# A change to a kernel

A Trainium2 kernel in Tile. Each change is traced through the code before it is run; then its result is given, and at the end why.

## The inputs

From the reference program:

~~~python
D_MODEL = 1024
BATCH = 1
SEQ = 512
DEPTH = 1
N_MIXERS = 4
QBLOCK = 128
NORM_EPS = 1e-6
NEG_BIG = -1e30
F32 = jnp.float32
DA_HEADS = 8
DA_HEAD_DIM = 64
DA_IN_WIDTH = 3 * DA_HEADS * 2 * DA_HEAD_DIM
NSA_HEADS = 16
NSA_KV_GROUPS = 2
NSA_HEAD_DIM = 64
NSA_QBLOCK = 64
CMP_BLOCK = 32
CMP_STRIDE = 16
CMP_HIDDEN = 256
SEL_BLOCK = 64
N_SELECT = 8
WINDOW = 512
NSA_IN_WIDTH = NSA_HEADS * NSA_HEAD_DIM + 6 * NSA_KV_GROUPS * NSA_HEAD_DIM + 3 * NSA_HEADS
GDN_HEADS = 8
GDN_HEAD_DIM = 128
GDN_CHUNK = 64
GDN_IN_WIDTH = 4 * GDN_HEADS * GDN_HEAD_DIM + 2 * GDN_HEADS
CONV_WIDTH = 4
LRU_WIDTH = D_MODEL
LRU_BLOCKS = 4
LRU_C = 8.0
N_GROUPS = 4
EXPERTS_PER_GROUP = 4
N_EXPERTS = N_GROUPS * EXPERTS_PER_GROUP
TOP_K_IN_GROUP = 2
D_EXPERT = 512
CTX_LEN = 256
GRID_W = 64
F_WIDTH = D_MODEL // 2
F_GROUPS = 4
F_GROUP_DIM = F_WIDTH // F_GROUPS
HEAD_DIM = 64
NA_WIDTH = D_MODEL - F_WIDTH
NA_HEADS = NA_WIDTH // HEAD_DIM
MIX_WIDTH = F_WIDTH + NA_WIDTH
WIN_ROWS_MAX = 8
def setup_inputs(seed=0):
    out = dict(first_inputs(seed))
    for name, value in second_inputs(seed + 1).items():
        if name != "x":
            out[name + "_2"] = value
    return out
def setup_inputs(seed=0):
    import zlib
    import numpy as np
    out = dict(_drawn_inputs(seed))
    spreads = {}
    factors = {'norm_ffn': 2.993,
     'da_q_norm': 4.668,
     'da_k_norm': 3.983,
     'da_lambda_q1': 2.874,
     'da_lambda_k2': 7.724,
     'da_subln': 3.412,
     'moe_b_group': 4.564,
     'moe_b_router': 8.0,
     'ctx_2': 2.855,
     'norm_g_2': 7.559,
     'b_ada_2': 3.702,
     'q_norm_g_2': 8.0,
     'k_norm_g_2': 8.0,
     'rel_bias_2': 40.174}
    for name, (base, spread) in spreads.items():
        noise = np.random.default_rng([zlib.crc32(name.encode()), seed]).standard_normal(out[name].shape)
        drawn = base * np.exp(spread * noise) if base else spread * noise
        out[name] = jnp.asarray(drawn.astype(out[name].dtype))
    for name, factor in factors.items():
        out[name] = (out[name] * factor).astype(out[name].dtype)
    return out
~~~

## The kernel

This version passes the check below. Parts that the changes do not touch are left out, as marked.

~~~python
import math
from contextlib import ExitStack
import numpy as np
import concourse.bass as bass
import concourse.tile as tile
from concourse import mybir
from concourse._compat import with_exitstack
F16 = mybir.dt.float16
F32 = mybir.dt.float32
I32 = mybir.dt.int32
AF = mybir.ActivationFunctionType
ALU = mybir.AluOpType
AX = mybir.AxisListType
PSUM = bass.MemoryType.PSUM
DRAM = bass.MemoryType.DRAM
P = 128
T = 512
D = 1024
NT = 4
KD = 8
EPS = 1e-6
NEG = -1e30
SW = 256.0
NE = 16
CAP = 96
NHALF = 257
def _table(items):
    t, n = {}, 0
    for name, w in items:
        t[name] = (n, n + w)
        n += w
    return t, n
COLS, NSMALL = _table((("qg", 1), ("kg", 1), ("subln", 1), ("q2g", 1), ("k2g", 1), ("g2", 8), ("cx", 8), ("cc", 8),
                       ("bada", 24), ("lam", 256), ("rb", 20), ("wr", 160), ("gffn", 8)))
CC, NCST = _table((("ident", 128), ("tri", 128), ("iota", CAP), ("g16", NE), ("e96", NE), ("sel", 2),
# ... lines 36 to 39 left out
    def put(name, a):
        c[:, CC[name][0]:CC[name][1]] = np.broadcast_to(np.asarray(a, np.float32), (P, CC[name][1] - CC[name][0]))
# ... lines 42 to 76 left out
def _window(rel):
    q = np.arange(P)
    k = np.arange(256)
    dr = k[None, :] % 8 - q[:, None] % 8 + 7
    dc = np.clip(k[None, :] // 8 - 8 - q[:, None] // 8, -15, 15) + 15
    return rel[:, dr, dc].transpose(1, 0, 2).reshape(P, 8 * 256)
@with_exitstack
def block_kernel(ctx: ExitStack, tc: tile.TileContext, a, out, dbg=None):
    nc = tc.nc
    const = ctx.enter_context(tc.tile_pool(name="const", bufs=1))
    big = ctx.enter_context(tc.tile_pool(name="big", bufs=1))
    wk = ctx.enter_context(tc.tile_pool(name="wk", bufs=1))
    tiny = ctx.enter_context(tc.tile_pool(name="tiny", bufs=3))
    psm = ctx.enter_context(tc.tile_pool(name="psm", bufs=3, space=PSUM))
    pst = ctx.enter_context(tc.tile_pool(name="pst", bufs=2, space=PSUM))
    pss = ctx.enter_context(tc.tile_pool(name="pss", bufs=3, space=PSUM))
    dram = ctx.enter_context(tc.tile_pool(name="dram", bufs=1, space=DRAM))
    def bank(kind, name):
        return {"mm": psm, "tp": pst, "sc": pss}[kind].tile([P, 512], F32, tag=kind, name=name)
    def slot(name):
        return big.tile([P, 4096], F32, tag="slot", bufs=9, name=name)
    def xslot(name):
        return slot(name)
    def w4(name, dt=F32):
        t = wk.tile([P, D], F32, tag="w4", bufs=5, name=name)
        return t if dt == F32 else t.bitcast(dt)
    def w2(name):
        return wk.tile([P, 512], F32, tag="w2", bufs=6, name=name)
    def sqt(name):
        return wk.tile([P, 512], F32, tag="sq", bufs=2, name=name)
    def h15(name):
        return wk.tile([P, 768], F16, tag="h15", bufs=5, name=name)
    def mm(o, lhsT, rhs, start, stop):
        nc.tensor.matmul(o, lhsT=lhsT, rhs=rhs, start=start, stop=stop)
    def mm3(o, lh, ll, rh, rl, first, last):
        mm(o, lh, rh, first, False)
        mm(o, lh, rl, False, False)
        mm(o, ll, rh, False, last)
    def stt(o, in0, sc, in1, op0=ALU.mult, op1=ALU.add):
        return nc.vector.scalar_tensor_tensor(o, in0, sc, in1, op0=op0, op1=op1)
    def hilo(h, l, src, scale=1.0):
        nc.scalar.activation(h, src, AF.Copy, scale=scale)
        if isinstance(scale, float) and scale == 1.0:
            return nc.vector.tensor_tensor(l, src, h, op=ALU.subtract)
        return stt(l, src, scale, h, op1=ALU.subtract)
    x_in = xslot("x_in").rearrange("p (t d) -> p t d", t=NT)
    cst = const.tile([P, NCST], F32, name="cst")
    gmixB = w4("gmixB")
    sm = const.tile([P, NSMALL], F32, name="sm")
    def S(name, i=0, n=1):
        lo = COLS[name][0]
        return sm[:, lo + i:lo + i + n]
    def K(name, i=0, n=None):
        lo, hi = CC[name]
        return cst[:, lo + i:(hi if n is None else lo + i + n)]
    ident = K("ident")
    mhalf = const.tile([P, 8], F32, name="mhalf")
    nc.gpsimd.memset(mhalf, -0.5)
    def load(src, name, width=4096, parts=1, q=None, between=()):
        t = slot(name)
        v = t[:, :width].rearrange("p (k n) -> p k n", k=src.shape[1])
        n = src.shape[1] // parts
        for i in range(parts):
            (q or nc.sync).dma_start(v[:, i * n:(i + 1) * n], src[:, i * n:(i + 1) * n])
            if i < len(between):
                between[i]()
        return t
    def cols(w, c):
        return w[:, c * 512:(c + 1) * 512].rearrange("(k p) n -> p k n", p=P)
    def rsqrt(ss, n, mult, eps, name):
        u = tiny.tile([P, n], F32, tag=f"rs{n}", name=name + "u")
        nc.vector.tensor_scalar(u, ss, mult, eps, op0=ALU.mult, op1=ALU.add)
        r = tiny.tile([P, n], F32, tag=f"rr{n}", name=name + "r")
        nc.gpsimd.tensor_tensor(r, u, mhalf[:, :n], op=ALU.pow)
        return r
    def row_rstd(src, name):
        ss = tiny.tile([P, 1], F32, tag="ss", name=name + "ss")
        junk = sqt(name + "j").bitcast(F16)
        nc.scalar.activation(junk, src, AF.Square, accum_out=ss)
        return rsqrt(ss, 1, 1.0 / D, EPS, name)
    def transpose_to(o, in_, n=P):
        nc.tensor.transpose(o, in_, ident[:n, :n])
    def flip_half(src, h, l, t, nm, scale, g):
        pt = bank("tp", f"{nm}{t}{g}")
        for k in range(4):
            transpose_to(pt[:, k * P:(k + 1) * P], src[:, (g * 4 + k) * P:(g * 4 + k + 1) * P])
        o = (slice(None), slice(g * 4, g * 4 + 4), slice(t * P, (t + 1) * P))
        hilo(h[o], l[o], pt.rearrange("p (k t) -> p k t", k=4), scale)
    def flip_rows(src, h, l, t, nm, scale):
        for g in range(2):
            flip_half(src, h, l, t, nm, scale, g)
    class Fill:
        def __init__(self, gen, total):
            self.gen, self.total, self.done, self.live = gen, total, 0, True
        def step(self, n=1):
            for _ in range(n):
                if self.live:
                    try:
                        next(self.gen)
                        self.done += 1
                    except StopIteration:
                        self.live = False
        def upto(self, frac):
            while self.live and self.done < frac * self.total:
                self.step()
        def drain(self):
            while self.live:
                self.step()
    def run_all(*gens):
        for g in gens:
            for _ in g:
                pass
    class Weights:
        def __init__(self, src, name, scale=SW, parts=1, pieces=4, width=4096, dst=None, q=None, between=(), pool=()):
            self.pool = pool
            self.r = load(src, name, width, parts, q, between)
            self.s = dst
            self.name, self.scale, self.pieces, self.width, self.i = name, scale, pieces, width, 0
        def piece(self, n=1):
            for _ in range(n):
# ... lines 197 to 202 left out
                h, l, r = self.s[:, 0, c], self.s[:, 1, c], self.r[:, c]
                if self.i in self.pool:
                    nc.scalar.activation(r, r, AF.Copy, scale=self.scale)
                    nc.scalar.activation(h, r, AF.Copy)
                    nc.gpsimd.tensor_tensor(l, r, h, op=ALU.subtract)
                else:
                    hilo(h, l, r, self.scale)
                self.i += 1
        @property
        def w(self):
            self.piece(self.pieces)
            v = self.s.rearrange("p v (k n) -> p v k n", n=512)
            return v[:, 0], v[:, 1]
    DQ = 1.0 / (64.0 * SW)
    def heads_norm(ps, o, name, desc):
        sq = sqt(name + "sq")
        nc.scalar.activation(sq, ps, AF.Square)
        ss = tiny.tile([P, 8], F32, tag="ss8", name=name + "ss8")
        nc.vector.reduce_sum(ss, sq.rearrange("p (h d) -> p h d", d=64), axis=AX.X)
        r = rsqrt(ss, 8, 1.0 / 64, EPS / (desc * desc), name)
        return lambda: nc.vector.tensor_tensor(o.rearrange("p (h d) -> p h d", d=64), ps.rearrange("p (h d) -> p h d", d=64),
                                               r[:, :, None].to_broadcast([P, 8, 64]), op=ALU.mult)
    def pairs_T(nats, gain, th, tl, name):
        n = len(nats) * P
        for j in range(4):
            pt = bank("tp", f"{name}p{j}")
            for t, nat in enumerate(nats):
                transpose_to(pt[:, t * P:(t + 1) * P], nat[:, j * P:(j + 1) * P])
            hilo(th[:, j, :n], tl[:, j, :n], pt[:, :n], gain(j))
            yield
    def project(ah, al, t, w, name, kk=range(KD), every=KD, dense=False, then=()):
        ps = bank("sc" if dense and (t + dense) % 2 == 0 else "mm", name)
        s = slice(t * P, (t + 1) * P)
        for i, k in enumerate(kk):
            mm3(ps, ah[:, k, s], al[:, k, s], w[0][:, k, :], w[1][:, k, :], k == kk[0], k == kk[-1])
            if i % every == every - 1 and k != kk[-1]:
                yield
                while then:
                    then.pop()()
        return ps
    def proj_heads(ah, al, n, w, gain, th, tl, desc, nm, nxt, every, late, done=None, dense=False, pop=1):
        nats = []
        scale = []
        for t in range(n):
            if t % 2 == 0:
                pair = w4(f"{nm}nat{t}")
            nat = pair[:, (t % 2) * 512:(t % 2) * 512 + 512]
            ps = done[t] if done else (yield from project(ah, al, t, w.w, f"{nm}{t}", every=every, dense=dense, then=scale))
            while scale:
                scale.pop()()
# ... lines 253 to 261 left out
    def proj_plain(ah, al, n, w, evac, nm, nxt, every, late, dense=False):
        for t in range(n):
            ps = yield from project(ah, al, t, w.w, f"{nm}{t}", every=every, dense=dense)
            if t == 0 and late:
                yield from late.pop()
            evac(t, ps)
            if nxt:
                nxt.piece(-(-4 // n))
            yield
    hT = slot("hT").bitcast(F16).rearrange("p (v k t) -> p v k t", v=2, k=KD)
    hTh, hTl = hT[:, 0], hT[:, 1]
    W = {}
    start = ExitStack()
    start.enter_context(tc.manual_schedule())
    def load_x(t):
        nc.sync.dma_start(x_in[:, t, :], a["x"][t * P:(t + 1) * P, :])
# ... lines 278 to 280 left out
    load_x(1)
    W["q0"] = Weights(cols(a["da_w_in"], 0), "wq0", parts=4, between=[lambda: load_x(2), lambda: load_x(3)])
    nc.sync.dma_start(sm, a["small"])
    W["k0"] = Weights(cols(a["da_w_in"], 2), "wk0")
    q0ps = {}
    def x_scale(t):
        rs0[t] = row_rstd(x_in[:, t, :], f"n{t}")
    def x_norm(t):
        stt(x_in[:, t, :], x_in[:, t, :], rs0[t], gmixB, op1=ALU.mult)
    def x_flip(t, g):
        flip_half(x_in[:, t, :], hTh, hTl, t, "hp", 64.0, g)
    def q0_part(t, p):
        if p == 0:
            q0ps[t] = bank("sc" if t == 3 else "mm", f"q0{t}")
        w = W["q0"].s.rearrange("p v (k n) -> p v k n", n=512)
        ts = slice(t * P, (t + 1) * P)
        for k in (2 * p, 2 * p + 1):
            mm3(q0ps[t], hTh[:, k, ts], hTl[:, k, ts], w[:, 0, k, :], w[:, 1, k, :], k == 0, k == KD - 1)
    def x_half(t):
        x_flip(t, 0)
        x_flip(t, 1)
# ... lines 302 to 330 left out
    lp = const.tile([P, 2], F32, name="lp")
# ... lines 332 to 335 left out
    csil = const.tile([P, KD, 32], F32, name="csil")
# ... lines 337 to 339 left out
    le = const.tile([P, 2], F32, name="le")
    nc.scalar.activation(le, lp, AF.Exp)
    lam = const.tile([P, 1], F32, name="lam")
    lt = const.tile([P, 1], F32, name="lt")
    nc.vector.tensor_sub(lt, le[:, 0:1], le[:, 1:2])
    nc.vector.tensor_scalar(lam, lt, 0.2, -1.0, op0=ALU.add, op1=ALU.mult)
    gq = const.tile([P, 8], F32, name="gq")
    gk = const.tile([P, 8], F32, name="gk")
    nc.vector.tensor_scalar(gq, K("gqs"), S("qg"), None, op0=ALU.mult)
    nc.vector.tensor_scalar(gk, K("gks"), S("kg"), None, op0=ALU.mult)
    g2 = const.tile([P, 2], F32, name="g2s")
    nc.vector.tensor_scalar_mul(g2, S("q2g", 0, 2), 16.0)
    wog = const.tile([P, 1], F32, name="wog")
    nc.vector.tensor_scalar_mul(wog, S("subln"), 0.8 * SW)
    tri = const.tile([P, P], F16, name="tri")
    nc.vector.tensor_copy(tri, K("tri"))
    ones = const.tile([P, P], F16, name="ones")
    nc.gpsimd.memset(ones, 1.0)
    misc = const.tile([P, 1152], F32, tag="misc", name="misc_a")
# ... lines 359 to 364 left out
    QK = [None, None]
    def proj_qkv(hf, every, nxt):
        late = []
        qk = QK[hf]
        vh, vl = vx[:, hf, 0], vx[:, hf, 1]
        W[f"v{hf}"] = Weights(cols(a["da_w_in"], 4 + hf), f"wv{hf}")
        yield from proj_heads(hTh, hTl, NT, W[f"q{hf}"], lambda j: gq[:, hf * 4 + j:hf * 4 + j + 1], qk[:, 0], qk[:, 1], DQ,
                              f"q{hf}", W[f"k{hf}"], every, late, None if hf else q0ps, not hf)
        if hf == 0:
            W["q1"] = Weights(cols(a["da_w_in"], 1), "wq1")
        yield from proj_heads(hTh, hTl, NT, W[f"k{hf}"], lambda j: gk[:, hf * 4 + j:hf * 4 + j + 1], qk[:, 2], qk[:, 3], DQ,
                              f"k{hf}", W[f"v{hf}"], every, late, None, 0 if hf else 2)
        if hf == 0:
            W["k1"] = Weights(cols(a["da_w_in"], 3), "wk1")
        def evac(t, ps):
            hilo(vh[:, t, :], vl[:, t, :], ps, 1.0 / SW)
        yield from proj_plain(hTh, hTl, NT, W[f"v{hf}"], evac, f"v{hf}", nxt, every, late, not hf)
    def qkslot(hf):
        QK[hf] = slot(f"qk{hf}").bitcast(F16).rearrange("p (v j t) -> p v j t", v=4, j=4)
    def attention(hf, fill, last=None):
# ... lines 385 to 390 left out
        def scores(h, i):
            n = P * (i + 1)
            nm = f"{hf * 4 + h}{i}"
            pscs = [bank("sc", f"s{nm}{c}") for c in range(2)]
            for step in range(3):
                for c in range(2):
                    r = slice(c * 64, c * 64 + 64)
                    A = (qh, qh, ql)[step]
                    B = (kh, kl, kh)[step]
                    mm(pscs[c][:, :n], A[r, h, i * P:(i + 1) * P], B[r, h, :n], step == 0, step == 2)
            st[h, i] = pscs
        def soft1(h, i):
# ... lines 403 to 406 left out
            if i == 0:
                sums_h[h] = tiny.tile([P, 2, 4], F32, tag="sums", name="sums" + nm)
            sums = sums_h[h]
            pex = []
            for c, ps in enumerate(st[h, i]):
                z = w2(f"z{nm}{c}")
                mx = tiny.tile([P, 1], F32, tag="mx", name=f"mx{nm}{c}")
                nc.vector.tensor_tensor_reduce(out=z[:, :n], in0=ps[:, :n], in1=master[:, 384 - P * i:],
                                               scale=1.0, scalar=-3e38, op0=ALU.add, op1=ALU.max, accum_out=mx)
                nmx = tiny.tile([P, 1], F32, tag="nmx", name=f"nmx{nm}{c}")
# ... lines 417 to 420 left out
        def soft2(h, i):
            n = P * (i + 1)
            nm = f"{hf * 4 + h}{i}"
            pex, sums = st[h, i], sums_h[h]
            rho = tiny.tile([P, 1], F32, tag="rho", name="rho" + nm)
            nc.vector.reciprocal(rho, sums[:, 1, i:i + 1])
            nc.vector.tensor_scalar(rho, rho, sums[:, 0, i:i + 1], lam, op0=ALU.mult, op1=ALU.mult)
            stt(pex[0][:, :n], pex[1][:, :n], rho, pex[0][:, :n])
            st[h, i] = pex[0]
        def flip(h, i):
            n = P * (i + 1)
            nm = f"{hf * 4 + h}{i}"
            pd = st[h, i]
            pt = bank("tp", "pt" + nm)
            for b in range(i + 1):
                transpose_to(pt[:, b * P:(b + 1) * P], pd[:, b * P:(b + 1) * P])
            pth, ptl = h15("pth" + nm), h15("ptl" + nm)
            hilo(pth[:, :n], ptl[:, :n], pt[:, :n], 256.0)
            st[h, i] = (pth, ptl)
        def values(h, i):
            if i == 0:
                pos[h] = bank("mm", f"o{hf * 4 + h}")
            pth, ptl = st.pop((h, i))
            hs = slice(h * P, (h + 1) * P)
            for b in range(i + 1):
                bs = slice(b * P, (b + 1) * P)
                mm3(pos[h][:, i * P:(i + 1) * P], pth[:, bs], ptl[:, bs], vh[:, b, hs], vl[:, b, hs], b == 0, b == i)
        def norm_o(h):
            head = hf * 4 + h
            po = pos[h]
            sq = sqt(f"osq{head}")
            nc.scalar.activation(sq, po, AF.Square)
            ss = tiny.tile([P, 4], F32, tag="oss", name=f"oss{head}")
            nc.vector.reduce_sum(ss, sq.rearrange("p (h d) -> p h d", d=P), axis=AX.X)
            ep = tiny.tile([P, 4], F32, tag="oep", name=f"oep{head}")
            s0 = sums_h[h][:, 0, :]
            stt(ep, s0, EPS * 128.0 * 16384.0 ** 2, s0, op1=ALU.mult)
            nc.vector.tensor_tensor(ss, ss, ep, op=ALU.add)
            r = rsqrt(ss, 4, 65536.0 / (128.0 * 16384.0 ** 2), 0.0, f"or{head}")
            pos[h] = (po, r)
        def scale_o(h):
            head = hf * 4 + h
            po, r = pos[h]
            on = w2(f"on{head}")
            nc.vector.tensor_tensor(on.rearrange("p (h d) -> p h d", d=P), po.rearrange("p (h d) -> p h d", d=P),
                                    r[:, :, None].to_broadcast([P, 4, P]), op=ALU.mult)
            pos[h] = on
        def flip_o(h):
            head = hf * 4 + h
            on = pos.pop(h)
            pt = bank("tp", f"ot{head}")
            for i in range(NT):
                transpose_to(pt[:, i * P:(i + 1) * P], on[:, i * P:(i + 1) * P])
            hilo(oTh[:, head, :].rearrange("p (c r) -> p c r", r=8), oTl[:, head, :].rearrange("p (c r) -> p c r", r=8),
                 pt.rearrange("p (r c) -> p c r", r=8))
        n = len(steps)
        for s in range(n + 4):
            if s < n:
                scores(*steps[s])
            fill.upto((s + 0.4) / (n + 1))
            if s < n:
                soft1(*steps[s])
            if 1 <= s <= n:
                flip(*steps[s - 1])
            if s >= 2 and (s - 2) % 4 == 3 and s - 2 < n:
                norm_o(steps[s - 2][0])
            fill.upto((s + 0.8) / (n + 1))
            if s < n:
                soft2(*steps[s])
            if s >= 3 and (s - 3) % 4 == 3 and s - 3 < n:
                scale_o(steps[s - 3][0])
            if 1 <= s <= n:
                values(*steps[s - 1])
            if last and s > n:
                last(s - n - 1)
            if s >= 4 and (s - 4) % 4 == 3 and s - 4 < n:
                flip_o(steps[s - 4][0])
        fill.drain()
    mod = const.tile([P, 24, 2], F32, name="mod")
    aff = const.tile([P, 2, KD], F32, name="aff")
    def modulation(n):
        r = load(cols(a["w_ada"], n), f"ada{n}").rearrange("p (k n) -> p k n", k=KD)
        yield
        ps = bank("sc", f"adap{n}")
        for k in range(KD):
            j = k % 4
            mm(ps[32 * j:32 * j + 32, :], csil[:, k, :], r[:, k, :], k < 4, k >= 4)
        yield
        ar = sqt(f"ar{n}")
        nc.scalar.activation(ar, ps, AF.Copy)
        yield
        mp = bank("sc", f"modp{n}")
        for q in range(4):
            mm(mp[:, q * 2:q * 2 + 2], ar[:, q * P:(q + 1) * P], K("sel"), True, True)
        nc.vector.tensor_tensor(mod[:, n * 4:n * 4 + 4, :], mp[:, :8].rearrange("p (n v) -> p n v", v=2),
                                S("bada", n * 4, 4)[:, :, None].to_broadcast([P, 4, 2]), op=ALU.add)
        yield
    def modulated():
        ada = {n: modulation(n) for n in range(6)}
        order = (2, 3, 0, 1, 4, 5)
        for n in order[:2]:
            next(ada[n])
        for i in range(6):
            yield from ada[order[i]]
            if i + 2 < 6:
                next(ada[order[i + 2]])
            if i == 3:
                for v in range(2):
                    stt(aff[:, v, :], mod[:, 8:16, v], 1.0, S("g2", 0, 8), op0=ALU.add, op1=ALU.mult)
    qkslot(0)
    side = Fill(modulated(), 18)
    for i, _ in enumerate(proj_qkv(0, 2, None)):
        side.upto((i - 8) / 36)
    side.drain()
    qkslot(1)
    oT = slot("oT").bitcast(F16).rearrange("p (v k t) -> p v k t", v=2, k=KD)
    oTh, oTl = oT[:, 0], oT[:, 1]
    W["q1"].piece(4)
    attention(0, Fill(proj_qkv(1, 2, None), 56))
    D2 = 1.0 / (16.0 * SW)
    ws = []
    XP = slot("XP").rearrange("p (t d) -> p t d", t=NT)
    yps = {}
    def out_part(t, c, half, kk):
        if kk[0] == 0:
            yps[t, c] = bank("sc" if half and c else "mm", f"y{half}{t}{c}")
        s = slice(t * P, (t + 1) * P)
        wh, wl = (v.rearrange("p (k c) n -> p k c n", c=2) for v in ws[half].w)
        for k in kk:
            mm3(yps[t, c], oTh[:, half * 4 + k, s], oTl[:, half * 4 + k, s], wh[:, k, c, :], wl[:, k, c, :], k == 0, k == 3)
    def out_add(t, c):
        cs = slice(c * 512, (c + 1) * 512)
        stt(XP[:, t, cs], yps[t, c], 1.0 / (64.0 * SW), XP[:, t, cs])
    def out_rows(t, c, half):
        out_part(t, c, half, [0, 1])
        if half == 0:
            yield
        out_part(t, c, half, [2, 3])
        out_add(t, c)
        yield
    def spread(col, o, nm):
        for c in range(2):
            ps = bank("mm", f"{nm}{c}")
            for q in range(4):
                mm(ps[:, q * P:(q + 1) * P], col(c * 4 + q).to_broadcast([P, P]), ident, True, True)
            nc.scalar.activation(o[:, c * 512:(c + 1) * 512], ps, AF.Copy)
            yield
    def wout(i):
        return Weights(a["da_w_out"][i * 512:(i + 1) * 512].rearrange("(k p) n -> p k n", p=P), f"wo{i}", wog, pool=range(4) if i else ())
    EW = []
    POOLED = {(0, 0): range(4), (0, 1): range(4), (0, 2): range(4)}
    def ahead(limit, q=None):
        while len(EW) < 3 * NE and sum(w.i < w.pieces for w in EW) < limit:
            e, j = divmod(len(EW), 3)
            nm = ("w_gate", "w_up", "w_down")[j]
            EW.append(Weights(a[nm][e].rearrange("(k p) n -> p k n", p=P), f"{nm}{e}", dst=sdown if j == 2 and e < NE - 2 else None, q=q, pool=POOLED.get((e, j), ())))
    def behind():
        xp = a["x"].rearrange("(r c) d -> c r d", r=8)
        for t in range(NT):
            nc.sync.dma_start(XP[:, t, :], xp[16 * t:16 * t + 16])
        ws.append(wout(1))
        for i in range(8):
            yield from out_rows(i // 2, i % 2, 0)
            if i >= 4:
                ws[1].piece(1)
    ws.append(wout(0))
    ws[0].piece(4)
    sdown = slot("sdown").bitcast(F16).rearrange("p (v n) -> p v n", v=2)
    def split(i, n=1):
        for i in range(i, i + n):
            EW[i // 4].piece()
    def early(i):
        if i == 0:
            ahead(3)
        split((0, 2, 4)[i], (2, 2, 1)[i])
        if i < 2:
            out_part(i, 0, 1, [0, 1, 2])
            out_part(i, 1, 1, [0, 1, 2])
    attention(1, Fill(behind(), 16), early)
    gainB = w4("gainB")
    nc.gpsimd.dma_start(gainB, a["norm_ffn"].partition_broadcast(P))
    nc.gpsimd.tensor_scalar(gainB, gainB, 64.0, None, op0=ALU.mult)
    XSh = const.tile([P, NT * D], F16, tag="late", name="XSh").rearrange("p (t d) -> p t d", t=NT)
    XS = [[XSh[:, t, :], w2(f"XSl{t}").bitcast(F16)] for t in range(NT)]
    y_d = dram.tile([NE * CAP, D], F32, name="y_d")
    lgp = bank("mm", "lgp")
    xTs = {}
    rs = {}
    def row_norm(t):
        rs[t] = row_rstd(XP[:, t, :], f"m{t}")
    def scaled_rows(t):
        xs = w4(f"xs{t}")
        stt(xs, XP[:, t, :], rs[t], gainB, op1=ALU.mult)
        nc.scalar.activation(XS[t][0], xs, AF.Copy)
        nc.gpsimd.tensor_tensor(XS[t][1], xs, XS[t][0], op=ALU.subtract)
    def flip_x(t, g):
        if g == 0:
            xTs[t] = w4(f"xT{t}").rearrange("p (k t) -> p k t", k=KD)
        pt = bank("tp", f"xTp{t}{g}")
        for k in range(4):
            transpose_to(pt[:, k * P:(k + 1) * P], XP[:, t, (g * 4 + k) * P:(g * 4 + k + 1) * P])
        o, i = xTs[t][:, g * 4:g * 4 + 4, :], pt.rearrange("p (k t) -> p k t", k=4)
        if g == 0:
            nc.scalar.activation(o, i, AF.Copy)
        else:
            nc.vector.tensor_copy(o, i)
    lgq = {}
    def last_logits():
        lgq[0] = bank("tp", "lgq")
        return lgq[0][:, :20]
    def logits(t):
        o = lgp[:, t * 20:(t + 1) * 20] if t < NT - 1 else last_logits()
        for k in range(KD):
            mm(o, xTs[t][:, k, :], wrg[:, k, :], k == 0, k == KD - 1)
    route = ExitStack()
    route.enter_context(tc.manual_schedule())
    def out_rest(t, c):
        out_part(t, c, 1, [3] if t < 2 else range(4))
        out_add(t, c)
    for t in range(NT - 1):
        split((5, 6, 7)[t], (1, 0, 1)[t])
        out_rest(t, 0)
        if t > 0:
            flip_x(t - 1, 0)
            flip_x(t - 1, 1)
        split((6, 9, 8)[t], (0, 0, 1)[t])
        out_rest(t, 1)
        row_norm(t)
        if t > 0:
            scaled_rows(t - 1)
            logits(t - 1)
        split(6, t == 1)
        ahead(3 if t < 2 else 4)
    if dbg == "x1":
        out_rest(3, 0)
        out_rest(3, 1)
        for t in range(NT):
            nc.sync.dma_start(out[t * P:(t + 1) * P, :], XP[:, t, :])
        return
    mk = const.tile([P, 1152], F32, tag="misc", name="misc_m")
    off = [0]
    def t3(shape, dt=F32):
        n = int(np.prod(shape))
        v = mk[:, off[0]:off[0] + n]
        off[0] += n
        if dt != F32:
            v = v.bitcast(dt)[:, :n]
        if len(shape) > 1:
            names = "abcd"[:len(shape)]
            v = v.rearrange(f"p ({' '.join(names)}) -> p {' '.join(names)}", **{c: s for c, s in zip(names, shape)})
        return v
    lg = t3([4, 20])
    def biased(t):
        stt(lg[:, t, :], lgp[:, t * 20:(t + 1) * 20] if t < NT - 1 else lgq[0][:, :20], rs[t], S("rb", 0, 20))
    out_rest(3, 0)
    flip_x(2, 0)
    flip_x(2, 1)
    scaled_rows(2)
    for t in range(2):
        biased(t)
    out_rest(3, 1)
    row_norm(3)
    logits(2)
    flip_x(3, 0)
    flip_x(3, 1)
    scaled_rows(3)
    biased(2)
    logits(3)
    biased(3)
    ahead(5)
    def first_max(v, n, oh, op=ALU.is_equal):
        m = t3([4])
        nc.vector.reduce_max(m, v, axis=AX.X)
        nc.vector.tensor_tensor(oh, v, m[:, :, None].to_broadcast([P, 4, n]), op=ALU.is_ge)
        stt(oh, oh, -64.0, K("g16", 0, n)[:, None, :].to_broadcast([P, 4, n]))
        i = t3([4])
        nc.vector.tensor_reduce(i, oh, axis=AX.X, op=ALU.min)
        nc.vector.tensor_tensor(oh, oh, i[:, :, None].to_broadcast([P, 4, n]), op=op)
        return m, oh
    lgg = lg[:, :, 0:4]
    mg, ohg = first_max(lgg, 4, t3([4, 4]), ALU.not_equal)
    les = t3([4, NE])
    stt(les.rearrange("p t (g e) -> p t g e", g=4), ohg[:, :, :, None].to_broadcast([P, 4, 4, 4]), NEG,
        lg[:, :, 4:20].rearrange("p t (g e) -> p t g e", g=4))
    OH = t3([2, 4, NE])
    m1, o1 = first_max(les, NE, OH[:, 0])
    les2 = t3([4, NE])
    stt(les2, o1, 4.0 * NEG, les)
    m2, o2 = first_max(les2, NE, OH[:, 1])
    A16 = t3([4, NE], F16)
    nc.vector.tensor_tensor(A16, o1, o2, op=ALU.add)
    pk = bank("sc", "pk")
    for t in range(NT):
        o = pk[:, t * NE:(t + 1) * NE]
        mm(o, tri, A16[:, t, :], True, t == 0)
        for u in range(t):
            mm(o, ones, A16[:, u, :], False, u == t - 1)
    for t in range(NT):
        mm(pk[:, 64:64 + NE], ones, A16[:, t, :], t == 0, t == NT - 1)
    rkp = pk[:, :64].rearrange("p (t e) -> p t e", t=4)
    rkm = t3([4, NE])
    stt(rkm, A16, -4096.0, rkp)
    SE = {}
    def chosen(se, rank):
        nc.vector.tensor_tensor(se, rank.to_broadcast([P, 4, CAP]), K("iota")[:, None, :].to_broadcast([P, 4, CAP]),
                                op=ALU.is_equal)
    def slots_of(e):
        SE[e] = h15(f"se{e}")[:, :4 * CAP].rearrange("p (t c) -> p t c", t=4)
        chosen(SE[e], rkm[:, :, e:e + 1])
    def picked(pt, se, g):
        for k in range(4):
            ds_ = slice((g * 4 + k) * P, (g * 4 + k + 1) * P)
            for t in range(NT):
                for v in range(2):
                    mm(pt[:, k * CAP:(k + 1) * CAP], XS[t][v][:, ds_], se[:, t, :], t + v == 0, t + v == NT)
    DG = 1.0 / (64.0 * SW)
    HS = 16.0
    W4 = 4 * CAP
    xgs, ht, psg = {}, {}, {}
    def pick(e):
        h, l = h15(f"xgh{e}"), h15(f"xgl{e}")
        for g in range(2):
            pt = bank("tp", f"xgp{e}{g}")
            picked(pt, SE[e], g)
            last = hilo(h[:, g * W4:(g + 1) * W4], l[:, g * W4:(g + 1) * W4], pt[:, :W4])
        xgs[e] = [v.rearrange("p (k t) -> p k t", k=KD) for v in (h, l)]
        return last
    def hidden(e, j, nxt):
        wh, wl = EW[3 * e + j].w
        h, l = xgs[e]
        ps = bank("mm", f"gu{j}_{e}")
        for m in range(4):
            ms = slice(m * P, (m + 1) * P)
            o = ps[:, m * CAP:(m + 1) * CAP]
            for k in range(KD):
                mm(o, wh[:, k, ms], h[:, k, :], k == 0, False)
                mm(o, wh[:, k, ms], l[:, k, :], False, False)
                mm(o, wl[:, k, ms], h[:, k, :], False, k == KD - 1)
            if nxt:
                nxt.piece()
        psg[e, j] = ps
    def silu(e):
        sg = w2(f"sg{e}")
        nc.scalar.activation(sg[:, :W4], psg[e, 0][:, :W4], AF.Silu, scale=DG)
        ht[e] = sg
    def gated(e):
        sg = ht[e]
        stt(sg[:, :W4], psg[e, 1][:, :W4], DG * HS, sg[:, :W4], op1=ALU.mult)
        hx = h15(f"hx{e}")
        hilo(hx[:, :W4], hx[:, W4:], sg[:, :W4])
        ht[e] = hx
    def down(e, nxt):
        hh, hl = ht[e][:, :W4], ht[e][:, W4:]
        wh, wl = (v.rearrange("p (f c) n -> p f c n", c=2) for v in EW[3 * e + 2].w)
        y = w4(f"y{e}")
        for c in range(2):
            ps = bank("sc", f"yp{e}{c}")
            for f in range(4):
                fs = slice(f * CAP, (f + 1) * CAP)
                mm3(ps[:CAP, :], hh[:, fs], hl[:, fs], wh[:, f, c, :], wl[:, f, c, :], f == 0, f == 3)
            if nxt:
                nxt.piece(2)
            cs = slice(c * 512, (c + 1) * 512)
            nc.scalar.activation(y[:CAP, cs], ps[:CAP, :], AF.Copy, scale=1.0 / (HS * SW))
        nc.gpsimd.dma_start(y_d[e * CAP:(e + 1) * CAP, :], y[:CAP, :])
    slots_of(0)
    split(9, 2)
    routed = pick(0)
    route.close()
    rest = ExitStack()
    rest.enter_context(tc.issue_after(routed.ins))
    EW[2].piece(4)
    slots_of(1)
    ex = t3([4, 4])
    nc.vector.tensor_tensor(ex, lgg, mg[:, :, None].to_broadcast([P, 4, 4]), op=ALU.subtract)
    nc.scalar.activation(ex, ex, AF.Exp)
    gate = t3([4])
    nc.vector.reduce_sum(gate, ex, axis=AX.X)
    nc.vector.reciprocal(gate, gate)
    wt = t3([2, 4])
    dl = t3([4])
    nc.vector.tensor_sub(dl, m2, m1)
    nc.scalar.activation(dl, dl, AF.Exp)
    den = t3([4])
    nc.vector.tensor_scalar(den, dl, 1.0, None, op0=ALU.add)
    nc.vector.reciprocal(den, den)
    nc.vector.tensor_tensor(wt[:, 0, :], den, gate, op=ALU.mult)
    nc.vector.tensor_tensor(wt[:, 1, :], wt[:, 0, :], dl, op=ALU.mult)
    rk = t3([4, NE])
    nc.vector.tensor_copy(rk, rkp)
    flag = t3([1], I32)
    nc.vector.tensor_reduce(flag, pk[:, 64:64 + NE], axis=AX.X, op=ALU.max)
    rsel = t3([2, 4])
    esel = t3([2, 4])
    pp = t3([2, 4, NE])
    nc.vector.tensor_tensor(pp, OH, rk[:, None].to_broadcast([P, 2, 4, NE]), op=ALU.mult)
    nc.vector.reduce_sum(rsel, pp, axis=AX.X)
    pe = pp.rearrange("p j t e -> p (j t) e")
    nc.vector.tensor_tensor(pe, OH.rearrange("p j t e -> p (j t) e"), K("e96")[:, None, :].to_broadcast([P, 8, NE]), op=ALU.mult)
    nc.vector.reduce_sum(esel, pp, axis=AX.X)
    posi = t3([2, 4], I32)
    stt(posi, rsel, CAP - 1.0, esel, op0=ALU.min)
    wmain = t3([2, 4])
    stt(wmain, rsel, float(CAP), wt, op0=ALU.is_lt, op1=ALU.mult)
    rest.close()
    for e in range(NE - 2):
        hidden(e, 0, EW[3 * e + 1])
        ahead(4)
        silu(e)
        slots_of(e + 2)
        pick(e + 1)
        nxt = EW[3 * e + 3]
        if e > 0:
            down(e - 1, nxt)
        else:
            nxt.piece(4)
        ahead(4)
        hidden(e, 1, EW[3 * e + 2])
        ahead(4)
        gated(e)
    tail = ExitStack()
    tail.enter_context(tc.manual_schedule())
    e = NE - 2
    hidden(e, 0, EW[3 * e + 1])
    silu(e)
    ahead(4)
    pick(e + 1)
    EW[3 * e + 2].piece(4)
    down(e - 1, None)
    hidden(e, 1, EW[3 * e + 3])
    cx = slot("ctx")
    crow = [cx[:, t * D:(t + 1) * D] for t in range(2)]
    AB = [cx[:, t * D:(t + 1) * D] for t in range(2, 4)]
    for t in range(2):
        nc.sync.dma_start(crow[t], a["ctx"][t * P:(t + 1) * P, :])
    gated(e)
    e = NE - 1
    hidden(e, 0, EW[3 * e + 1])
    silu(e)
    W["k"] = Weights(cols(a["w_in"], 3), "bk")
    down(e - 1, EW[3 * e + 2])
    W["v"] = Weights(cols(a["w_in"], 4), "bv")
    crs = [row_rstd(crow[t], f"cn{t}") for t in range(2)]
    for t in range(2):
        nc.vector.tensor_scalar(crow[t], crow[t], crs[t], None, op0=ALU.mult)
    hidden(e, 1, None)
    W["k"].piece(1)
    gated(e)
    run_all(spread(lambda k: aff[:, 0, k:k + 1], AB[0], "aB"))
    run_all(spread(lambda k: mod[:, k, 0:1], AB[1], "bB"))
    most = nc.values_load(flag[0:1, 0:1], min_val=0, max_val=2 * T)
    with tc.If(most > CAP):
        rj, w16, tmp = t3([4, NE]), t3([4, NE]), t3([4, NE])
        nc.vector.tensor_copy(rj, rkm)
        for j in range(2):
            nc.vector.tensor_tensor(w16 if j == 0 else tmp, OH[:, j], wt[:, j, :, None].to_broadcast([P, 4, NE]), op=ALU.mult)
        nc.vector.tensor_tensor(w16, w16, tmp, op=ALU.add)
        y2_d = dram.tile([CAP, D], F32, name="y2_d")
        rr, rw, ri = t3([4]), t3([4]), t3([4], I32)
        with tc.For_i(1, (T + CAP - 1) // CAP, 1):
            nc.vector.tensor_scalar(rj, rj, -float(CAP), None, op0=ALU.add)
            with tc.For_i(0, NE, 1) as e:
                se = h15("xse")[:, :W4].rearrange("p (t c) -> p t c", t=4)
                chosen(se, rj[:, :, 0:1])
                xgT = w4("xxgT")[:, :KD * CAP].rearrange("p (k t) -> p k t", k=KD)
                for g in range(2):
                    pt = bank("tp", f"xxgp{g}")
                    picked(pt, se, g)
                    nc.vector.tensor_scalar(xgT[:, g * 4:g * 4 + 4, :].rearrange("p k t -> p (k t)"), pt[:, :W4], 1.0 / 64.0,
                                            None, op0=ALU.mult)
                pgu = []
                for j, nm in enumerate(("w_gate", "w_up")):
                    r = slot("x" + nm).rearrange("p (k n) -> p k n", k=KD)
                    nc.sync.dma_start(r, a[nm][bass.ds(e, 1)].rearrange("o (k p) n -> p (o k) n", p=P))
                    ps = bank("mm", f"xgu{j}")
                    for m in range(4):
                        for k in range(KD):
                            mm(ps[:, m * CAP:(m + 1) * CAP], r[:, k, m * P:(m + 1) * P], xgT[:, k, :], k == 0, k == KD - 1)
                    pgu.append(ps)
                sg = w2("xsg")
                nc.scalar.activation(sg[:, :W4], pgu[0][:, :W4], AF.Silu)
                nc.vector.tensor_tensor(sg[:, :W4], pgu[1][:, :W4], sg[:, :W4], op=ALU.mult)
                r = slot("xw_down").rearrange("p (k n) -> p k n", k=4)
                nc.sync.dma_start(r, a["w_down"][bass.ds(e, 1)].rearrange("o (k p) n -> p (o k) n", p=P))
                y = w4("xy")
                for c in range(2):
                    ps = bank("sc", f"xyp{c}")
                    cs = slice(c * 512, (c + 1) * 512)
                    for f in range(4):
                        mm(ps[:CAP, :], sg[:, f * CAP:(f + 1) * CAP], r[:, f, cs], f == 0, f == 3)
                    nc.vector.tensor_copy(y[:CAP, cs], ps[:CAP, :])
                nc.sync.dma_start(y2_d[:, :], y[:CAP, :])
                nc.vector.tensor_scalar(rr, rj[:, :, 0], 4096.0, None, op0=ALU.add)
                nc.vector.tensor_scalar(ri, rr, 0.0, CAP - 1.0, op0=ALU.max, op1=ALU.min)
                stt(rw, rr, 0.0, w16[:, :, 0], op0=ALU.is_ge, op1=ALU.mult)
                stt(rw, rr, float(CAP), rw, op0=ALU.is_lt, op1=ALU.mult)
                for t in range(NT):
# ... lines 918 to 926 left out
    def fetch(t):
        for j in range(2):
            nc.gpsimd.indirect_dma_start(out=yg[j][:, t, :], out_offset=None, in_=y_d[:, :],
                                         in_offset=bass.IndirectOffsetOnAxis(ap=posi[:, j, t:t + 1], axis=0))
    def combined(t):
        for j in range(2):
            stt(XP[:, t, :], yg[j][:, t, :], wmain[:, j, t:t + 1], XP[:, t, :])
# ... lines 934 to 941 left out
    cnT = const.tile([P, 4096], F16, tag="late", name="cnT")
    cnh, cnl = (cnT[:, i * 2048:(i + 1) * 2048].rearrange("p (k t) -> p k t", k=KD) for i in range(2))
    def context_cols(k):
        pt = bank("tp", f"cnp{k}")
        for t in range(2):
            transpose_to(pt[:, t * P:(t + 1) * P], crow[t][:, k * P:(k + 1) * P])
        u = sqt(f"cnu{k}")[:, :256]
        nc.scalar.activation(u, pt[:, :256], AF.Identity, scale=aff[:, 1, k:k + 1], bias=mod[:, k, 1:2])
        hilo(cnh[:, k, :], cnl[:, k, :], u, 16.0)
# ... lines 951 to 958 left out
    def row_scale(t):
        rr[t] = row_rstd(XP[:, t, :], f"xn{t}")
    def row_affine(t):
        x = w4(f"xr{t}")
        stt(x, XP[:, t, :], rr[t], AB[0], op1=ALU.mult)
        nc.gpsimd.tensor_tensor(x, x, AB[1], op=ALU.add)
        xr[t] = x
    def row_flip(t):
        flip_rows(xr[t], xh, xl, t, "xnp", 16.0)
    def evac_vc(t, ps):
        hilo(vch[:, t, :], vcl[:, t, :], ps, 1.0 / SW)
    late = []
    cps = {}
    def project_c(nm, t, kk=range(KD)):
        if kk[0] == 0:
            cps[nm, t] = bank("sc" if nm == "vc" else "mm", f"{nm}{t}")
        w = W[nm[0]].w
        s = slice(t * P, (t + 1) * P)
        for k in kk:
            mm3(cps[nm, t], cnh[:, k, s], cnl[:, k, s], w[0][:, k, :], w[1][:, k, :], k == 0, k == KD - 1)
    def load_bias(j):
        nb = lc[:, 1024:1536]
        nc.gpsimd.dma_start(nb, a["nbias"][:, j * 512:(j + 1) * 512])
        nc.gpsimd.tensor_scalar(nb, nb, 2048.0, None, op0=ALU.mult)
# ... lines 983 to 1010 left out
    row_scale(3)
    W["q"] = Weights(cols(a["w_in"], 2), "bq", q=nc.scalar)
    row_affine(2)
    row_flip(1)
# ... lines 1015 to 1021 left out
    maskb = const.tile([P, 1152], F32, tag="misc", name="misc_b")
    mask = maskb[:, :768]
    nc.sync.dma_start(mask, a["mask"])
    lc = const.tile([P, 2048], F32, tag="late", name="late_b")
# ... lines 1026 to 1037 left out
    xw = [xw[:, v] for v in range(2)]
    W["ng"] = Weights(cols(a["w_in"], 5), "ngw")
    ngv = slot("ngv")
    ng = ngv[:, :2048].rearrange("p (t n) -> p t n", t=NT)
    vx16 = ngv[:, 2048:].bitcast(F16).rearrange("p (v t n) -> p v t n", v=2, t=NT)
    vxh, vxl = vx16[:, 0], vx16[:, 1]
    for i, b in enumerate((1, 2, 3, 0)):
        ps = bank("sc" if i % 2 else "mm", f"vx{b}")
        vw = W["v"].w
        for k in range(KD):
            bh, bl = (v[:, k, :] for v in xw) if b == 0 else (v[:, k, 128 * b - 64:128 * b + 64] for v in (xh, xl))
            mm3(ps, bh, bl, vw[0][:, k, :], vw[1][:, k, :], k == 0, k == KD - 1)
        if i == 0:
            run_all(late.pop())
        hilo(vxh[:, b, :], vxl[:, b, :], ps, 1.0 / SW)
        W["q"].piece()
    W["f"] = Weights(cols(a["w_in"], 0), "bf")
    run_all(proj_heads(xh, xl, NT, W["q"], lambda j: g2[:, 0:1], qxh, qxl, D2, "qx", W["ng"], KD, late, None, True))
    for t in range(NT):
        s = slice(t * P, (t + 1) * P)
        ps = bank("sc" if t % 2 else "mm", f"ng{t}")
        gw = W["ng"].w
        for k in range(KD):
# ... lines 1061 to 1069 left out
    SC = 1.0 / 65536.0
    def fourier():
# ... lines 1072 to 1079 left out
        def first(g):
            fh, fl = fold[g]
            ps = bank("mm", f"ab{g}")
            for s in range(2):
                for q in range(2):
                    cs = slice(q * 256 + s * P, q * 256 + (s + 1) * P)
                    ds_ = slice(q * P, (q + 1) * P)
                    mm3(ps[:, s * 256 + q * P:s * 256 + (q + 1) * P], fh[:, cs], fl[:, cs], dfg[:, 0, ds_], dfg[:, 1, ds_],
                        True, True)
            nyp = bank("tp", f"nyp{g}")
            mm3(nyp[0:1, :P], fh[:, 512:513], fl[:, 512:513], dfg[:, 0, :P], dfg[:, 1, :P], True, True)
            yield
# ... lines 1092 to 1094 left out
        for g in range(4):
# ... lines 1096 to 1117 left out
            yield
        W["fg"] = Weights(cols(a["w_in"], 1), "fgw")
        yield from first(3)
        cw = slot("dfts").bitcast(F16).rearrange("p (v n) -> p v n", v=2)
# ... lines 1122 to 1125 left out
        nys = const.tile([1, 257], F16, name="nys")
        nc.vector.tensor_scalar(nys, nyq, 1024.0, None, op0=ALU.mult)
        for g in range(4):
# ... lines 1129 to 1148 left out
            yield
        f4 = Weights(a["w_four"].rearrange("(k p) n -> p k n", p=P), "wfour", width=2048)
        fos = {}
        def fouriered(t):
# ... lines 1153 to 1159 left out
            yield
            pt = bank("tp", f"fT{t}")
            for k in range(4):
                transpose_to(pt[:, k * P:(k + 1) * P], fg[:, 512 + k * P:512 + (k + 1) * P])
            hilo(cTh[:, 0:4, s], cTl[:, 0:4, s], pt.rearrange("p (k t) -> p k t", k=4), 4.0)
        for t in range(NT):
# ... lines 1166 to 1169 left out
            if t == NT - 1:
                W["o0"] = Weights(cols(a["w_out"], 0), "bo0")
            yield
            if t > 0:
# ... lines 1174 to 1177 left out
    ISC = 1.0 / 2048.0
    KEYS = [[(0, 448, 64), (64, 0, 192)], [(0, 64, 256)], [(0, 192, 256)], [(0, 320, 192), (192, 0, 64)]]
    VB = [[0, 1], [1, 2], [2, 3], [3, 0]]
    def neighbours(fill):
        steps = [(j, t) for j in range(4) for t in range(NT)]
        st, pos = {}, {}
        def scores(j, t):
            pscs = [bank("sc", f"ns{t}{j}{c}") for c in range(2)]
            for (o, s0, n), (bh, bl) in [(x, (kxh, kxl)) for x in KEYS[t]] + [((256, 0, 256), (kch, kcl))]:
                for step in range(3):
                    for c in range(2):
                        r = slice(c * 64, c * 64 + 64)
                        A = (qxh, qxh, qxl)[step]
                        B = (bh, bl, bh)[step]
                        mm(pscs[c][:, o:o + n], A[r, j, t * P:(t + 1) * P], B[r, j, s0:s0 + n], step == 0, step == 2)
            st[j, t] = pscs
        def soft(j, t):
            if t == 0:
# ... lines 1196 to 1198 left out
                pos[j, "s"] = tiny.tile([P, 8], F32, tag="nsum", name=f"nsum{j}")
            sums = pos[j, "s"]
            zs = []
            for c in range(2):
# ... lines 1203 to 1208 left out
                mx = tiny.tile([P, 1], F32, tag="mx", name="mx" + nm)
                nc.vector.tensor_tensor_reduce(out=z, in0=st[j, t][c], in1=m, scale=1.0, scalar=-3e38, op0=ALU.add,
                                               op1=ALU.max, accum_out=mx)
                nmx = tiny.tile([P, 1], F32, tag="nmx", name="nmx" + nm)
# ... lines 1213 to 1216 left out
        def flip(j, t):
            ps = []
            for c in range(2):
                z = st[j, t][c]
                nm = f"n{j}{t}{c}"
                pt = bank("tp", "pt" + nm)
                for b in range(4):
                    transpose_to(pt[:, b * P:(b + 1) * P], z[:, b * P:(b + 1) * P])
                pth, ptl = h15("pth" + nm), h15("ptl" + nm)
                hilo(pth[:, :512], ptl[:, :512], pt, 256.0)
                ps.append((pth, ptl))
            st[j, t] = ps
        def values(j, t):
            if t == 0:
                pos[j] = bank("mm", f"na{j}")
            for c in range(2):
                pth, ptl = st[j, t][c]
                hs = slice((2 * j + c) * 64, (2 * j + c + 1) * 64)
                os_ = slice((2 * t + c) * 64, (2 * t + c + 1) * 64)
                for b in range(4):
                    bs = slice(b * P, (b + 1) * P)
                    vh, vl, vb = (vxh, vxl, VB[t][b]) if b < 2 else (vch, vcl, b - 2)
                    mm3(pos[j][:, os_], pth[:, bs], ptl[:, bs], vh[:, vb, hs], vl[:, vb, hs], b == 0, b == 3)
        def gated_o(j):
            rc = tiny.tile([P, 8], F32, tag="nrc", name=f"nrc{j}")
            nc.vector.reciprocal(rc, pos[j, "s"])
            nc.vector.tensor_scalar(rc, rc, 1.0 / 4096.0, None, op0=ALU.mult)
            on = sqt(f"non{j}")
            nc.vector.tensor_tensor(on.rearrange("p (h d) -> p h d", d=64), pos[j].rearrange("p (h d) -> p h d", d=64),
                                    rc[:, :, None].to_broadcast([P, 8, 64]), op=ALU.mult)
            nc.vector.tensor_tensor(on.rearrange("p (t d) -> p t d", t=4), on.rearrange("p (t d) -> p t d", t=4),
                                    ng[:, :, j * P:(j + 1) * P], op=ALU.mult)
            pos[j] = on
        def flip_o(j):
            pt = bank("tp", f"nT{j}")
            for t in range(NT):
                transpose_to(pt[:, t * P:(t + 1) * P], pos[j][:, t * P:(t + 1) * P])
            hilo(cTh[:, 4 + j, :], cTl[:, 4 + j, :], pt, 4.0)
# ... lines 1255 to 1273 left out
    gxc = const.tile([P, KD], F32, name="gxc")
    nc.vector.tensor_scalar(gxc, mod[:, 16:24, 0], 1.0 / (4.0 * SW), None, op0=ALU.mult)
    run_all(spread(lambda k: gxc[:, k:k + 1], gB, "gB"))
    W["o1"] = Weights(cols(a["w_out"], 1), "bo1")
    ow = [W["o0"].w, W["o1"].w]
    op = out.rearrange("(r c) d -> c r d", r=8)
# ... lines 1280 to 1290 left out
def host_arrays(i):
# ... lines 1292 to 1294 left out
    parts = {
        "qg": np.tile(f("da_q_norm")[0], 2)[:, None],
        "kg": np.tile(f("da_k_norm")[0], 2)[:, None],
        "subln": f("da_subln")[0][:, None],
        "q2g": np.tile(f("q_norm_g_2")[0], 2)[:, None],
        "k2g": np.tile(f("k_norm_g_2")[0], 2)[:, None],
# ... lines 1301 to 1309 left out
    return {
        "x": f("x")[0], "small": np.concatenate([parts[n] for n in COLS], 1), **_consts(),
        "da_w_in": f("da_w_in")[0], "da_w_out": f("da_w_out")[0], "norm_mix": f("norm_mix")[0], "norm_ffn": f("norm_ffn")[0],
        "w_gate": f("moe_w_gate")[0], "w_up": f("moe_w_up")[0], "w_down": f("moe_w_down")[0],
        "w_ada": f("w_ada_2")[0], "w_in": f("w_in_2")[0], "w_four": f("w_four_2")[0], "w_out": f("w_out_2")[0],
        "ctx": f("ctx_2")[0], "nbias": _window(f("rel_bias_2")[0]),
    }
def kernel(**inputs):
# ... lines 1318 to 1322 left out
    for n, v in arrays.items():
        aps[n[3:]] = nc.dram_tensor(n, v.shape, mybir.dt.from_np(v.dtype), kind="ExternalInput").ap()
    out = nc.dram_tensor("out", (T, D), F32, kind="ExternalOutput").ap()
# ... lines 1326 to 1330 left out
~~~

## The check

Each version is built for the chip and then run in the instruction-level simulator with its race detector on. The run must end, and the outputs must be finite and agree with the reference within bounds. A version can fail by a data race, a semaphore race, a deadlock, NaN or inf, wrong values, a read of memory that it has not written, or a refusal by the build. The simulator fills memory that was never written with NaN and refuses most reads of bytes that still belong to an earlier tile. Tile gives a tile its slot at its first write; tiles of one tag take their slots in the order in which the code first writes them, while other ready work may be reordered; a deadlock over slots is found when the kernel is built. The race detector takes semaphore waits and drains, with what follows from them, as order. Queue order serves between TensorE's matmuls and transposes, except in the row-tile case below; on another engine it does not order a compute instruction's write after an earlier compute instruction's read, whatever the distance. It also counts as data races, when nothing orders them, two engines on one PSUM bank and 32-partition quadrant, reads included; two matmuls from different row tiles of one tiling mode into one bank and quadrant; and two Pool instructions in which different Q7 cores both read or both write the same 16 partitions, the cores being counted from each operand's start partition. A wait on an engine's compute instruction covers its earlier compute instructions. Most reads of SBUF or PSUM bytes last written under another tensor's name are refused, padding included.

## Change 1, to the kernel above

~~~diff
--- before.py
+++ after.py
@@ -566,7 +566,7 @@
             nc.scalar.activation(o[:, c * 512:(c + 1) * 512], ps, AF.Copy)
             yield
     def wout(i):
-        return Weights(a["da_w_out"][i * 512:(i + 1) * 512].rearrange("(k p) n -> p k n", p=P), f"wo{i}", wog, pool=range(4) if i else ())
+        return Weights(a["da_w_out"][i * 512:(i + 1) * 512].rearrange("(k p) n -> p k n", p=P), f"wo{i}", wog)
     EW = []
     POOLED = {(0, 0): range(4), (0, 1): range(4), (0, 2): range(4)}
     def ahead(limit, q=None):
@@ -596,6 +596,8 @@
         if i < 2:
             out_part(i, 0, 1, [0, 1, 2])
             out_part(i, 1, 1, [0, 1, 2])
+        else:
+            out_part(2, 1, 1, [0, 1, 2])
     attention(1, Fill(behind(), 16), early)
     gainB = w4("gainB")
     nc.gpsimd.dma_start(gainB, a["norm_ffn"].partition_broadcast(P))
@@ -626,7 +628,7 @@
             nc.vector.tensor_copy(o, i)
     lgq = {}
     def last_logits():
-        lgq[0] = bank("tp", "lgq")
+        lgq[0] = bank("sc", "lgq")
         return lgq[0][:, :20]
     def logits(t):
         o = lgp[:, t * 20:(t + 1) * 20] if t < NT - 1 else last_logits()
@@ -635,26 +637,12 @@
     route = ExitStack()
     route.enter_context(tc.manual_schedule())
     def out_rest(t, c):
-        out_part(t, c, 1, [3] if t < 2 else range(4))
+        out_part(t, c, 1, [3] if t < 2 or (t, c) == (2, 1) else range(4))
         out_add(t, c)
-    for t in range(NT - 1):
-        split((5, 6, 7)[t], (1, 0, 1)[t])
-        out_rest(t, 0)
-        if t > 0:
-            flip_x(t - 1, 0)
-            flip_x(t - 1, 1)
-        split((6, 9, 8)[t], (0, 0, 1)[t])
-        out_rest(t, 1)
-        row_norm(t)
-        if t > 0:
-            scaled_rows(t - 1)
-            logits(t - 1)
-        split(6, t == 1)
-        ahead(3 if t < 2 else 4)
     if dbg == "x1":
-        out_rest(3, 0)
-        out_rest(3, 1)
         for t in range(NT):
+            out_rest(t, 0)
+            out_rest(t, 1)
             nc.sync.dma_start(out[t * P:(t + 1) * P, :], XP[:, t, :])
         return
     mk = const.tile([P, 1152], F32, tag="misc", name="misc_m")
@@ -672,21 +660,40 @@
     lg = t3([4, 20])
     def biased(t):
         stt(lg[:, t, :], lgp[:, t * 20:(t + 1) * 20] if t < NT - 1 else lgq[0][:, :20], rs[t], S("rb", 0, 20))
+    out_rest(0, 0)
+    out_rest(0, 1)
+    row_norm(0)
+    out_rest(1, 0)
+    out_rest(1, 1)
+    out_rest(2, 1)
+    flip_x(0, 0)
+    flip_x(0, 1)
+    row_norm(1)
+    out_rest(2, 0)
+    scaled_rows(0)
+    logits(0)
+    flip_x(1, 0)
+    flip_x(1, 1)
+    row_norm(2)
     out_rest(3, 0)
+    scaled_rows(1)
+    logits(1)
+    biased(0)
+    split(5)
     flip_x(2, 0)
     flip_x(2, 1)
+    out_rest(3, 1)
+    biased(1)
+    row_norm(3)
     scaled_rows(2)
-    for t in range(2):
-        biased(t)
-    out_rest(3, 1)
-    row_norm(3)
     logits(2)
     flip_x(3, 0)
     flip_x(3, 1)
     scaled_rows(3)
+    logits(3)
     biased(2)
-    logits(3)
     biased(3)
+    split(6, 2)
     ahead(5)
     def first_max(v, n, oh, op=ALU.is_equal):
         m = t3([4])
@@ -784,7 +791,7 @@
             nc.scalar.activation(y[:CAP, cs], ps[:CAP, :], AF.Copy, scale=1.0 / (HS * SW))
         nc.gpsimd.dma_start(y_d[e * CAP:(e + 1) * CAP, :], y[:CAP, :])
     slots_of(0)
-    split(9, 2)
+    split(8, 3)
     routed = pick(0)
     route.close()
     rest = ExitStack()
~~~

### Trace

1. Hunks in order.
 - `wout`: drops the `pool=` argument, so wo1 is split by `hilo` instead of the GpSimd branch.
 - `early(2)`: adds `out_part(2, 1, 1, [0, 1, 2])`, one more `sc` bank written at the end of the second attention.
 - `last_logits`: `lgq` moves from tag `tp` (2 banks) to `sc` (3 banks).
 - `out_rest`: (2,1) now runs only k = 3. The row loop is removed, and the dbg path gets its own calls.
 - A straight list of calls replaces the loop. It touches `mm`, `tp`, `sc`, `w4`, `sq`, tiny tags `ss`/`rs1`/`rr1`, `lg`, XP and XS.
 - Splits and loads: `split(5)`, `split(6, 2)`, one `ahead(5)`, then `split(8, 3)` for `split(9, 2)`.

2. wo1 conversion. `self.i in self.pool` with the default `()` is false, so `hilo(h, l, r, self.scale)` runs with `scale = wog`, a [P,1] fp32 tile. It issues an ACT Copy with a pointer scale, then `stt(l, src, scale, h, op1=ALU.subtract)` on VectorE. Are these operands legal? Everything is in SBUF from partition 0, and the ScalarE and VectorE pages of the Trainium skill both allow a [P,1] scalar read per partition. wo0 is built with an empty pool and the same `wog`, so the arithmetic is the same form: h = fp16(r·wog), l = r·wog − h. `wog` is written long before. The GpSimd read of `r` vanishes along with its own ordering needs, and nothing outside that branch read the scaled `r`.

3. Is wo1 fully split when the new `out_part` reads it? `ws[1].piece(1)` runs for i = 4..7 in `behind`. At s = n+1 the fraction (n+1.4)/(n+1) exceeds 1, so `fill.upto` runs `behind` to its end before `last(0)`. Besides, `.w` calls `self.piece(self.pieces)`. The stop condition inside `piece` is left out, but `.w` calls it on every use.

4. Does the early (2,1) group read finished attention output? It is called as `last(2)` at s = n+3, before `flip_o` of the last head in that same trip. It reads `oTh[:, 4 + k]` for k = 0, 1, 2, which are heads 4, 5 and 6. With four steps per head (the `% 4` tests), head 6 is flipped four trips earlier, at s = n−1. Head 7 is k = 3, and that is left to `out_rest(2, 1)`, issued after attention. The cut at three is therefore right.

5. Accumulation of y(2,1). `kk[0] == 0` creates the bank and `k == 0` gives the start flag; `out_rest` passes `[3]`, so no second bank is created and `k == 3` closes the group. Does another start clear its bits meanwhile? A start clears one 2 KiB bank, and the tile owns a whole bank, [P,512] F32. Tiles (2,0), (3,0) and (3,1) get `range(4)`; (0,*) and (1,*) get `[3]` after their early parts. Each k is counted once.

6. `sc` banks, 3 in all. First writes in order: the last scores, y01 (early 0), y11 (early 1), y21 (early 2), y31, lgq, pk. The last scores are read by `soft1` at s = n−1, so all three banks come free before early(0). y01, y11 and y21 then hold all three. Could anything ask for a fourth before an `out_add`? Until `out_rest(0, 1)` no `sc` tile is written: `behind` uses half 0, hence `mm`. y31 comes after `out_add(0, 1)`; lgq in `logits(3)` comes after `out_add(1, 1)`; pk comes after `out_add(2, 1)`. Every claim follows the release that it needs in code order, so no cycle forms here.

7. `mm` banks, 3 in all. y00 and y10 are held from early; the last head's `pos` is released by `scale_o` at s = n+2. Next first writes: y20 in `out_rest(2, 0)`, lgp in `logits(0)`, y30. The old order wrote lgp before y20; does the swap matter? y20 fits in the third bank, and y00 and y10 are already added to XP. lgp and y30 take those banks. The first MoE `mm` tile comes much later.

8. `tp` banks: flips write, then ACT (g = 0) or DVE (g = 1) evacuates. With lgq gone from the tag, each tile is transient.

9. tiny, 3 buffers: the tightest place. `rs[t]` is an `rr1` tile, read by `scaled_rows(t)` and last by `biased(t)`. `row_norm(0)`, `(1)` and `(2)` fill all three buffers. `row_norm(3)` needs the slot of rs[0]. Is `biased(0)` ahead of it? The list has `scaled_rows(1)`, `logits(1)`, `biased(0)`, the flips of 2, `out_rest(3, 1)`, `biased(1)`, `row_norm(3)`. Both readers of rs[0] precede, so `biased(0)` closes the deadlock question. The `ss` and `rs1` tiles die inside `rsqrt`; the `sq` junk is transient.

10. `w4`, 5 buffers: gainB, xT0, xs0, xT1, xs1 are five. xT2 needs xT0's slot; `logits(0)`, its last reader, precedes. xs2 needs xs0's, last read by the GpSimd subtract in `scaled_rows(0)`. xT3 follows `logits(1)`, and xs3 follows `scaled_rows(1)`. gainB lasts until `scaled_rows(3)` without blocking anything.

11. Data order on XP. `row_norm(0)` and `flip_x(0)` follow both adds of row block 0; `row_norm(1)` and `flip_x(1)` follow both of 1; `row_norm(2)` follows (2,1) then (2,0); `row_norm(3)` and `flip_x(3)` follow (3,0) and (3,1). `logits(t)` always follows `flip_x(t)`, and each `biased(t)` follows its `logits(t)` and `row_norm(t)`. No stale statistic arises.

12. lgp is one bank written by TensorE and read by VectorE in alternation: `logits(1)`, `biased(0)`, `biased(1)`, `logits(2)`. A PSUM collision? Both touch the same tile, and Tile orders two engines within one tensor's bank. A start in `logits(2)` clears bits over the bank but leaves data; groups 0 and 1 are complete, so column values survive, as the Trainium skill's PSUM page states. lgq has its own bank, so `logits(3)` before `biased(2)` conflicts with nothing.

13. Weight pieces. Early does EW0 ×4 and EW1 ×1. New: `split(5)` → EW1 second, `split(6, 2)` → indices 6 and 7, EW1 third and fourth. `split(8, 3)` gives EW2 three, and `EW[2].piece(4)` finishes it. Old: EW1 at 5, at t = 1 and at 7; EW2 one plus two. The totals agree.

14. `slot`, 9 buffers. `ahead(5)` sees only EW2 unfinished and loads EW3..EW6; the old three calls also ended at EW6. Live once `split(8, 3)` writes sdown: XP, sdown, EW0.s, EW1.s, EW2.r plus four loads, nine, if `piece` allocates `s` as a slot (that line is left out). The loads start later but claim no extra slot.

15. `lg` sits in the `misc` buffer. `mk` is defined before the new list, and the first write is `biased(0)`, after attention's last use of `master`. The dbg branch returns before any of this in its own mode only.

16. No fault was met. The riskiest places are the third `rr1` buffer, closed by `biased(0)` before `row_norm(3)`, and the third `sc` bank held from early(2), closed by `out_add(0, 1)` before y31. The remaining doubt is in the unseen scheduler behaviour under `manual_schedule`. The forecast is that the version will pass.

Verdict before the run: it passes the check (chance of passing: 88 in 100).

### Result

The version passed the check.

## Why change 1 passed

A near version deadlocked:

~~~text
DeadlockException: Deadlock detected!
Tile m3r_3086 (needed by I-3087, InstTensorTensor from kernel.py::150) is waiting for a slot of tag 'rr1' of pool 'tiny' (bufs=3); all of that tag's slots are held by m0r_2945, m1r_2977, m2r_3023.
Tile sdown_2007 (needed by I-3264, InstActivation from kernel.py::206) is waiting for a slot of tag 'slot' of pool 'big' (bufs=9); all of that tag's slots are held by XP_1995, w_down0_2842, w_down1_3141, w_gate0s_2844, w_gate1_3137, w_gate2_3143, w_up0_2840, w_up0s_2899, w_up1_3139.
If the tiles on a line above must be live at the same time, raise bufs= for their tag or give some of them another tag.
  line 1331, in kernel: with tile.TileContext(nc) as tc:
~~~

From that version to this one:

~~~diff
--- before.py
+++ after.py
@@ -646,4 +646,19 @@
             nc.sync.dma_start(out[t * P:(t + 1) * P, :], XP[:, t, :])
         return
+    mk = const.tile([P, 1152], F32, tag="misc", name="misc_m")
+    off = [0]
+    def t3(shape, dt=F32):
+        n = int(np.prod(shape))
+        v = mk[:, off[0]:off[0] + n]
+        off[0] += n
+        if dt != F32:
+            v = v.bitcast(dt)[:, :n]
+        if len(shape) > 1:
+            names = "abcd"[:len(shape)]
+            v = v.rearrange(f"p ({' '.join(names)}) -> p {' '.join(names)}", **{c: s for c, s in zip(names, shape)})
+        return v
+    lg = t3([4, 20])
+    def biased(t):
+        stt(lg[:, t, :], lgp[:, t * 20:(t + 1) * 20] if t < NT - 1 else lgq[0][:, :20], rs[t], S("rb", 0, 20))
     out_rest(0, 0)
     out_rest(0, 1)
@@ -664,8 +679,10 @@
     scaled_rows(1)
     logits(1)
+    biased(0)
     split(5)
     flip_x(2, 0)
     flip_x(2, 1)
     out_rest(3, 1)
+    biased(1)
     row_norm(3)
     scaled_rows(2)
@@ -675,21 +692,6 @@
     scaled_rows(3)
     logits(3)
-    mk = const.tile([P, 1152], F32, tag="misc", name="misc_m")
-    off = [0]
-    def t3(shape, dt=F32):
-        n = int(np.prod(shape))
-        v = mk[:, off[0]:off[0] + n]
-        off[0] += n
-        if dt != F32:
-            v = v.bitcast(dt)[:, :n]
-        if len(shape) > 1:
-            names = "abcd"[:len(shape)]
-            v = v.rearrange(f"p ({' '.join(names)}) -> p {' '.join(names)}", **{c: s for c, s in zip(names, shape)})
-        return v
-    lg = t3([4, 20])
-    def biased(t):
-        stt(lg[:, t, :], lgp[:, t * 20:(t + 1) * 20] if t < NT - 1 else lgq[0][:, :20], rs[t], S("rb", 0, 20))
-    for t in range(NT):
-        biased(t)
+    biased(2)
+    biased(3)
     split(6, 2)
     ahead(5)
~~~

The tightest place is tag `rr1` of pool `tiny`, `bufs=3`. `rsqrt` returns such a tile as `rs[t]`; it is read by `scaled_rows(t)` and last by `biased(t)`. `row_norm(0)`, `row_norm(1)` and `row_norm(2)` fill the three slots, so `row_norm(3)` can be given one only after `biased(0)`. This version issues `biased(0)` after `logits(1)` and `biased(1)` after `out_rest(3, 1)`, both ahead of `row_norm(3)`. The kernel before the change also ran `biased(0)` and `biased(1)` first, in `for t in range(2)`.

The near version kept all four `biased` calls after `logits(3)`. Its message says `m3r_3086` waits while `m0r_2945`, `m1r_2977` and `m2r_3023` hold every slot. Under `manual_schedule`, `scaled_rows(3)` stands before `biased(0)` on VectorE and needs m3r, so the slot could never come free. Moving `mk`, `t3`, `lg` and `biased` upward is what lets the calls move.

The `sdown` line is likely a consequence: `w_up0_2840` is still held because `split(6, 2)` stands behind the jam. In the passing order it is split before `sdown` is first written.

The deciding rule, that a slot stays held until its tile's last reader, comes from the message and the code. The near version gave no program.

On a chip. No chip run of this version is shown, and a pass in the simulator leaves that open.

The trace in hindsight. The forecast was right. Step 9 decided it: it named the third `rr1` buffer, counted the holders and found `biased(0)` before `row_norm(3)`, exactly the order that the near version lacked.

Step 14 is false in "the old three calls also ended at EW6": the loop's three `ahead` calls end at EW5, and the fourth call, `ahead(5)`, adds EW6. Its count of nine live `slot` tiles holds: XP, sdown, two split weights, EW2's load and EW3 to EW6.

Step 4 rested on the left-out `steps` order and steps 3 and 14 on `piece`. The pass settles the scheduler doubt of step 16 for this build.

To carry over. When calls are reordered under a manual schedule, find for each small tag the last reader of every tile, and check that the last reader of at least one tile holding a slot is issued before the first write that exceeds `bufs`. A tile kept in a Python dict such as `rs` may have a reader far below.
